# A change to a kernel

A Trainium2 kernel in Tile. Each change is traced through the code before it is run; then its result is given, and at the end why.

## The inputs

From the reference program:

~~~python
D_MODEL = 1024
BATCH = 1
SEQ = 512
DEPTH = 2
CHUNK = 64
QBLK = 128
POOL_WIDTH = D_MODEL
POOL_GROUPS = 4
POOL_GROUP = POOL_WIDTH // POOL_GROUPS
POOL_WINDOWS = (2, 4, 8, 16)
DIFF_QK_DIM = 128
DIFF_V_DIM = 2 * DIFF_QK_DIM
DIFF_HEADS = D_MODEL // DIFF_V_DIM
DIFF_QK_WIDTH = DIFF_HEADS * 2 * DIFF_QK_DIM
DIFF_V_WIDTH = DIFF_HEADS * DIFF_V_DIM
ROT_DIM = DIFF_QK_DIM // 4
ROPE_THETA = 500000.0
N_BRANCHES = 2
IN_WIDTH = POOL_WIDTH + 2 * DIFF_QK_WIDTH + DIFF_V_WIDTH + N_BRANCHES * D_MODEL
FFN_HIDDEN = -(-8 * D_MODEL // (3 * 256)) * 256
NORM_EPS = 1e-6
kernel_name = "hybrid_pool_diffattn_gated_block"
_drawn_inputs = setup_inputs
def setup_inputs(seed: int = 0) -> dict:
    key = jax.random.key(seed)
    ks = jax.random.split(key, 16)
    f32 = jnp.float32
    nrm = lambda k, shp, std: jax.random.normal(k, shp, f32) * std
    return {
        "x": jax.random.normal(ks[0], (BATCH, SEQ, D_MODEL), f32),
        "norm1_g": 1.0 + nrm(ks[1], (DEPTH, D_MODEL), 0.02),
        "w_in": nrm(ks[2], (DEPTH, D_MODEL, IN_WIDTH), D_MODEL ** -0.5),
        "q_norm_g": 1.0 + nrm(ks[3], (DEPTH, DIFF_QK_DIM), 0.02),
        "k_norm_g": 1.0 + nrm(ks[4], (DEPTH, DIFF_QK_DIM), 0.02),
        "lam_q1": nrm(ks[5], (DEPTH, DIFF_QK_DIM), 0.1),
        "lam_k1": nrm(ks[6], (DEPTH, DIFF_QK_DIM), 0.1),
        "lam_q2": nrm(ks[7], (DEPTH, DIFF_QK_DIM), 0.1),
        "lam_k2": nrm(ks[8], (DEPTH, DIFF_QK_DIM), 0.1),
        "subln_g": 1.0 + nrm(ks[9], (DEPTH, DIFF_V_DIM), 0.02),
        "pool_w": nrm(ks[10], (DEPTH, POOL_GROUPS, POOL_GROUP, POOL_GROUP), POOL_GROUP ** -0.5),
        "pool_scale": 1.0 + nrm(ks[11], (DEPTH, POOL_WIDTH), 0.02),
        "w_out": nrm(ks[12], (DEPTH, D_MODEL, D_MODEL), D_MODEL ** -0.5),
        "norm2_g": 1.0 + nrm(ks[13], (DEPTH, D_MODEL), 0.02),
        "w_ffn_in": nrm(ks[14], (DEPTH, D_MODEL, 2 * FFN_HIDDEN), D_MODEL ** -0.5),
        "w_ffn_out": nrm(ks[15], (DEPTH, FFN_HIDDEN, D_MODEL), FFN_HIDDEN ** -0.5),
    }
def setup_inputs(seed=0):
    import zlib
    import numpy as np
    out = dict(_drawn_inputs(seed))
    spreads = {}
    factors = {'q_norm_g': 6.743,
     'k_norm_g': 6.864,
     'lam_k2': 4.866,
     'subln_g': 5.255,
     'pool_scale': 4.975,
     'norm2_g': 3.154}
    for name, (base, spread) in spreads.items():
        noise = np.random.default_rng([zlib.crc32(name.encode()), seed]).standard_normal(out[name].shape)
        drawn = base * np.exp(spread * noise) if base else spread * noise
        out[name] = __import__('jax').numpy.asarray(drawn.astype(out[name].dtype))
    for name, factor in factors.items():
        out[name] = (out[name] * factor).astype(out[name].dtype)
    return out
~~~

## The kernel

This version passes the check below. Parts that the changes do not touch are left out, as marked.

~~~python
import heapq
import math
from contextlib import ExitStack
import concourse.bass as bass
import concourse.tile as tile
from concourse import mybir
from concourse.masks import make_identity
from concourse._compat import with_exitstack
F32 = mybir.dt.float32
F32R = mybir.dt.float32r
BF16 = mybir.dt.bfloat16
AF = mybir.ActivationFunctionType
ALU = mybir.AluOpType
AX = mybir.AxisListType
PSUM = bass.MemoryType.PSUM
P = 128
D = 1024
S = 512
L = 2
NT = S // P
KD = D // P
QK = 128
VD = 256
CHUNK = 64
ROT = 32
HALF = ROT // 2
THETA = 500000.0
FF = 2816
EPS = 1e-6
WINDOWS = (2, 4, 8, 16)
MASKED = -3.0e38
RAWS, SPLITS = 7, 6
WARM = 8
GROUPS = (0, 4, 8, 12, 16)
PRODUCTS = (1, 4, 5, 6, 2, 7, 3)
LOADS = {1: (0, 0), 4: (1, 4), 5: (1, 0), 2: (0, 4)}
UNITS = {(0, 2): [(-1, 0)], (0, 7): [(-1, 1)], (0, 3): [(-1, 2)], (1, 1): [(-1, 3)],
         (1, 7): [(0, 0)], (1, 3): [(0, 1)], (2, 1): [(0, 2)], (2, 4): [(0, 3)],
         (2, 7): [(1, 0)], (2, 3): [(1, 1)], (3, 1): [(1, 2)], (3, 4): [(1, 3)],
         (3, 7): [(2, 0)], (3, 3): [(2, 1)], (4, 1): [(2, 2)], (4, 7): [(2, 3)]}
ODD = 20
HIDDEN_AT = {ODD: ("m",), 0: ("mj", "u"), 4: ("pr", "m"), 8: ("mj", "u"), 12: ("pr", "m"), 16: ("mj", "u")}
R_QG, R_LAM = 0, 256
ORDER = (3, 2, 1, 0)
SCORE_WAIT, PROB_WAIT, AV_WAIT, NORM_WAIT, MERGE_WAIT = 33600, 25200, 11400, 15000, 15000
QK_AWAY, SCORE_AWAY, PROB_AWAY, AV_AWAY, MERGE_AWAY = 28000, 26000, 32000, 18000, 24000
NORMED, ROTATED, JOINED, GATED, SUMMED, GATE = 7200, 2400, 2400, 4800, 9600, 2400
HIDDEN_DELAYS = (26000, 28000), (8000, 14000)
def weight_plan():
    plan = []
    def block(name, layer, cols, k0=0, k1=KD):
        for k in range(k0, k1, 2):
            plan.append((name, layer, (k, k + 1), cols))
    def span(*parts):
        return [c for a, n in parts for c in range(a, a + n)]
    def qk(j):
        return span((1024 + 256 * j, 256), (2048 + 256 * j, 256))
    def vg(j):
        return span((3072 + 256 * j, 256), (5120 + 256 * j, 256))
    def ug(j):
        return span((256 * j, 256), (4096 + 256 * j, 256))
    def gate_up(f):
        return span((P * f, 256), (FF + P * f, 256))
    for layer in range(L):
        for i, j in enumerate(ORDER):
            block("w_in", layer, qk(j))
            if i >= 2:
                for cb in range(2):
                    k = 2 * ORDER[i - 2]
                    block("w_out", layer, span((512 * cb, 512)), k, k + 2)
            block("w_in", layer, vg(j))
            if i:
                block("w_in", layer, ug(ORDER[i - 1]))
        block("w_in", layer, ug(ORDER[3]))
        ks = [2 * j + a for j in ORDER[2:] for a in range(2)]
        for d in range(4):
            plan.append(("w_out", layer, ks, span((P * d, P), (P * (d + 4), P))))
        for k in range(4):
            plan.append(("w_ffn_in", layer, (k, k + 4), gate_up(ODD)))
        def out(f0, pairs):
            for i in pairs:
                plan.append(("w_ffn_out", layer, range(f0, f0 + 4), span((256 * i, 256))))
        def quarter(f0, side, k0, h):
            plan.append(("w_ffn_in", layer, (k0 + 2 * h, k0 + 2 * h + 1), gate_up(f0 + 2 * side)))
        for g, f0 in enumerate(GROUPS):
            for n in PRODUCTS:
                for h in range(2 if n in LOADS else 0):
                    quarter(f0, *LOADS[n], h)
                for source, i in UNITS.get((g, n), ()):
                    if source < 0:
                        if not i % 2:
                            block("w_ffn_out", layer, span((256 * i, 512)), ODD, ODD + 2)
                    else:
                        out(GROUPS[source], (i,))
        out(GROUPS[-2], range(4))
        out(GROUPS[-1], range(4))
    return plan
# ... lines 98 to 108 left out
):
    nc = tc.nc
    const = ctx.enter_context(tc.tile_pool(name="const", bufs=1))
    sb = ctx.enter_context(tc.tile_pool(name="sb", bufs=1))
    ps = ctx.enter_context(tc.tile_pool(name="ps", bufs=1, space=PSUM))
    hbm = ctx.enter_context(tc.tile_pool(name="hbm", bufs=1, space=bass.MemoryType.DRAM))
    def mm_ps():
        return ps.tile([P, 512], F32, name="mm", tag="mm", bufs=8)
    s_ps = tr_ps = mm_ps
    const.tile([P, 32], F32, name="pad")
    ident = const.tile([P, P], F32, name="ident")
    tab = const.tile([P, 2 * NT * ROT + 4 * 16], F32, name="tab")
    mhalf = const.tile([P, 4], F32, name="mhalf")
    scale = const.tile([P, 3 * L * KD + 4 * L], F32, name="scale")
    lam_tile = const.tile([P, 3 * L], F32, name="lam")
    neglam = [lam_tile[:, i:i + 1] for i in range(L)]
    l2s = [lam_tile[:, L + 2 * i:L + 2 * i + 2] for i in range(L)]
    cos_t = tab[:, :NT * ROT].rearrange("p (t r) -> p t r", t=NT)
    sin_t = tab[:, NT * ROT:2 * NT * ROT].rearrange("p (t r) -> p t r", t=NT)
    inv_t = tab[:, 2 * NT * ROT:].rearrange("p (j c) -> p j c", j=4)
    for tag, width, bufs in (("ss", 1, 4), ("r", 4, 4), ("ss4", 4, 4), ("st", 2, 4), ("mx", 2, 4), ("rc", 2, 4), ("sso", 1, 4),
                             ("head", 16, 2), ("stats", 24, 2)):
        sb.tile([P, width], F32, name=tag, tag=tag, bufs=bufs)
    sb.tile([P, 4, 4, ROT], F32, name="m12", tag="m12")
    halves = [sb.tile([P, 2, S], F32, name=f"res{i}", tag=f"res{i}") for i in range(KD // 2)]
    res = [halves[d // 2][:, d % 2, :] for d in range(KD)]
    lams = [sb.tile([P, 2, 2, QK], F32, name="lv", tag="up", bufs=2) for i in range(L)]
    sb.tile([P, 16 + S], F32, name="us", tag="us", bufs=2)
    def spread(row):
        return row.partition_broadcast(P)
    rotary, rms_rows = {}, {}
    def gain_column(layer, i):
        k = 3 * L * KD + 4 * layer + i
        return scale[:, k:k + 1]
    def head_gains(layer):
        g = sb.tile([P, 2, S], F32, name="hg", tag="hg")
        rms_rows[layer] = g[:, 1, :]
        cs, sn = rotary[layer] = [g[:, 0, i * VD:(i + 1) * VD].rearrange("p (a t r) -> p a t r", a=2, t=NT) for i in range(2)]
        row = sb.tile([P, 2, ROT], F32, name="gr", tag="m12")
        for a in range(2):
            nc.sync.dma_start(row[:, a, :], spread(rows[layer][R_QG + QK * a:R_QG + QK * a + ROT]))
        for a in range(2):
            def times(to, table, gains):
                nc.gpsimd.tensor_tensor(to, table, gains.unsqueeze(1).broadcast_to(list(table.shape)), op=ALU.mult)
# ... lines 153 to 158 left out
    def lambdas():
        for layer in range(L):
            lam_init = 0.8 - 0.6 * math.exp(-0.3 * layer)
            lv, nl = lams[layer], neglam[layer]
            lp = sb.tile([P, 2, QK], F32, name="lp", tag="qn", bufs=3)
            nc.vector.tensor_mul(lp, lv[:, :, 0, :], lv[:, :, 1, :])
            l2 = l2s[layer]
            nc.vector.tensor_reduce(l2, lp, axis=AX.X, op=ALU.add)
            nc.scalar.activation(l2, l2, AF.Exp)
            nc.vector.tensor_sub(nl, l2[:, 1:2], l2[:, 0:1])
            nc.vector.tensor_scalar_add(nl, nl, -lam_init)
    plan = weight_plan()
    at = [0]
    transfers = []
    def split(hi, lo, src):
        return nc.scalar.copy(hi, src), nc.vector.tensor_sub(lo, src, hi.bitcast(F32))
    def split_half(hi, lo, src):
        half = nc.scalar.activation(hi, src, AF.Copy, scale=0.5)
        return half, nc.vector.scalar_tensor_tensor(lo, src, 0.5, hi.bitcast(F32), op0=ALU.mult, op1=ALU.subtract)
    def loaded():
        i = at[0]
        at[0] += 1
        raw = sb.tile([P, 2, 512], F32, name="raw", tag="raw", bufs=RAWS)
        transfers.append(nc.sync.dma_start(raw.rearrange("p a b -> p (a b)"), wts[i]))
        return raw, i
    made = [None, None]
    def parts(raw, piece_no=None):
        hi = sb.tile([P, 2, 512], F32R, name="whi", tag="whi", bufs=SPLITS)
        lo = sb.tile([P, 2, 512], F32R, name="wlo", tag="wlo", bufs=SPLITS)
        if piece_no is None:
            made[:] = split(hi, lo, raw)
        else:
            nc.scalar.copy(hi, raw)
            made[0] = nc.scalar.activation(lo, raw, AF.Copy, scale=-1.0)
            nc.gpsimd.dma_start(lo.rearrange("p a b -> p (a b)"), wts[piece_no], accum_op=ALU.add)
        return hi, lo
    def rows_of(pair, n=2):
        hi, lo = (x.rearrange("p a b -> p (a b)").rearrange("p (k c) -> p k c", k=n) for x in pair)
        return [(hi[:, k, :], lo[:, k, :]) for k in range(n)]
    def piece(n=2, by_dma=False):
        raw, i = loaded()
        return rows_of(parts(raw, i if by_dma else None), n)
    def wblock(n):
        return [pair for _ in range(n // 2) for pair in piece()]
    clock = [0]
    waiting = []
    count = [0]
    running = [False]
    def later(delay, what):
        heapq.heappush(waiting, (clock[0] + delay, count[0], what))
        count[0] += 1
    def after(delay, what):
        if delay:
            later(delay, what)
        else:
            what()
    def run_due(done=None):
        if running[0]:
            return
        running[0] = True
        while waiting and (waiting[0][0] <= clock[0] if done is None else not done()):
            heapq.heappop(waiting)[2]()
        running[0] = False
        assert done is None or done()
    chain = [None]
    def chained():
        return tc.issue_after(chain[0].ins) if chain[0] is not None else ExitStack()
    def three(acc, a, b, start, stop):
        (ah, al), (bh, bl) = a, b
        check = dict(skip_group_check=True)
        nc.tensor.matmul(acc, lhsT=ah, rhs=bh, start=start, stop=False, **check)
        nc.tensor.matmul(acc, lhsT=ah, rhs=bl, start=False, stop=False, **check)
        last = nc.tensor.matmul(acc, lhsT=al, rhs=bh, start=False, stop=stop, **check)
        clock[0] += 3 * 512
        return last
    def in_turn(acc, pairs, start=True, stop=True):
        for i, (a, b) in enumerate(pairs):
            run_due()
            with chained() if not i else ExitStack():
                last = three(acc, a, b, start and not i, stop and i == len(pairs) - 1)
        chain[0] = last
    def product(acc, pairs):
        n = len(pairs)
        for i, ((ah, al), (bh, bl)) in enumerate(pairs):
            run_due()
            nc.tensor.matmul(acc, lhsT=ah, rhs=bh, start=i == 0, stop=False)
            nc.tensor.matmul(acc, lhsT=ah, rhs=bl, start=False, stop=False)
            last = nc.tensor.matmul(acc, lhsT=al, rhs=bh, start=False, stop=i == n - 1)
            clock[0] += 3 * acc.shape[-1]
        return last
    def transpose(dst, src):
        nc.tensor.transpose(dst, src, ident)
        clock[0] += 2 * P
    def turned(src, n, tag=None, bufs=1, near=None, wait=0):
        if near is None:
            near = sb.tile([P, n * P], F32, name="near", tag=tag, bufs=bufs)
        away = hbm.tile([P, n * P], F32, name="away", tag="away", bufs=8)
        nc.vector.transpose(near.rearrange("p (c k j) -> p k c j", c=4, k=n), src.rearrange("p (k c i) -> p k c i", k=n, c=4))
        nc.sync.dma_start(away, near)
        def back():
            for c in range(4):
                nc.sync.dma_start(
                    near[32 * c:32 * (c + 1), :].rearrange("i (q r) -> i q r", q=4),
                    away.rearrange("(q i) (c r) -> c i q r", q=4, c=4)[c])
        def back_behind():
            with tc.issue_after(transfers[-1].ins):
                back()
        if wait:
            later(wait, back_behind)
        else:
            back()
        return near.rearrange("p (q k j) -> p k q j", q=4, k=n)
    def squares_of(x):
        return x.rearrange("p k (q j) -> p k q j", q=4)
    def rsqrt_mean(ss, n, width, times=(1.0,), eps=None):
        r = sb.tile([P, width], F32, name="r", tag="r", bufs=4)
        part = width // len(times)
        for i, f in enumerate(times):
            cs = slice(i * part, (i + 1) * part)
            e = EPS / (f * f) if eps is None else eps[i]
            nc.vector.tensor_scalar(r[:, cs], ss[:, cs], 1.0 / (n * f * f), e, op0=ALU.mult, op1=ALU.add)
        nc.gpsimd.tensor_tensor(r, r, mhalf[:, :width], op=ALU.pow)
        return r
    def small(name, width=1):
        return sb.tile([P, width], F32, name=name, tag=name, bufs=4)
    ready = set()
    def need(*keys):
        run_due(lambda: all(k in ready for k in keys))
    def gain(i, k):
        return scale[:, L * KD + i * KD + k:L * KD + i * KD + k + 1]
    def new_xT():
        xh = sb.tile([P, KD, S], F32R, name="xh", tag="xh")
        xl = sb.tile([P, KD, S], F32R, name="xl", tag="xl")
        return xh, xl
    def pair(name, tag, n):
        return [sb.tile([P, n, S], F32R, name=name + part, tag=tag, bufs=2) for part in "hl"]
    def rotate(qn, t, layer):
        cs, sn = rotary[layer]
        both = sb.tile([P, 4, 4, ROT], F32, name="m12", tag="m12")
        def by(to, x, table):
            to, x = (v.rearrange("p (a h) r -> p a h r", a=2) for v in (to, x))
            nc.vector.tensor_mul(to, x, table.unsqueeze(2).broadcast_to(list(x.shape)))
        m1, m2 = both[:, 0], both[:, 1]
        by(m1, qn[:, :, :ROT], cs[:, :, t, :])
        for a in range(2):
            b = (1 - a) * HALF
            here = slice(a * HALF, (a + 1) * HALF)
            by(m2[:, :, here], qn[:, :, b:b + HALF], sn[:, :, t, here])
        nc.vector.tensor_add(qn[:, :, :ROT], m1, m2)
    def token(t):
        return slice(t * P, (t + 1) * P)
    nc.scalar.dma_start(scale, scales)
    cold = sb.tile([P, 512], BF16, name="cold", tag="mt", bufs=3)
    nc.vector.memset(cold, 0.0)
    loaded_table = sb.tile([P, 1], F32, name="table", tag="sso", bufs=4)
# ... lines 314 to 317 left out
    for _ in range(WARM):
        nc.tensor.matmul(warm, lhsT=cold[:, :P], rhs=cold, start=True, stop=True)
    xh, xl = new_xT()
    wraws = [sb.tile([P, 4, 512], F32, name="raw4", tag="qk", bufs=2) for _ in range(2)]
    first_acc = [tr_ps(), tr_ps(), s_ps(), s_ps()]
    squares = [None]
    ones = const.tile([P, 1], F32, name="ones")
    nc.vector.memset(ones, 1.0)
    stats = [None]
    folded = [None]
    def square_pair(src, n=2):
        sq = sb.tile([P, 2, S], F32, name="sq", tag="mj", bufs=2)
        if n == 1:
            nc.scalar.activation(sq, src[0], AF.Square)
        else:
            for a in range(2):
                nc.scalar.activation(sq[:, a, :], src[a], AF.Square)
        if squares[0] is None:
            squares[0] = sq
        else:
            nc.vector.tensor_add(squares[0], squares[0], sq)
    def token_stats(full, bank=mm_ps):
        st = sb.tile([P, 6, NT], F32, name="stats", tag="stats", bufs=2)
        stats[0] = st
        sq = sb.tile([P, S], F32, name="sq2", tag="ta", bufs=2)
        folded[0] = nc.vector.tensor_add(sq, squares[0][:, 0, :], squares[0][:, 1, :])
        squares[0] = None
        ss = bank()[:, :NT]
        for t in range(NT):
            nc.tensor.matmul(ss[:, t:t + 1], lhsT=sq[:, token(t)], rhs=ones, start=True, stop=True)
        nc.vector.tensor_scalar(st[:, 0, :], ss, 1.0 / D, EPS, op0=ALU.mult, op1=ALU.add)
        nc.gpsimd.tensor_tensor(st[:, 1, :], st[:, 0, :], mhalf, op=ALU.pow)
# ... lines 350 to 355 left out
    def first_step(i):
        xr = halves[i]
        wr = wraws[i // 2][:, i % 2 * 2:(i % 2 + 1) * 2, :]
        hi = sb.tile([P, 2, 512], F32R, name="whi", tag="whi", bufs=SPLITS)
        lo = sb.tile([P, 2, 512], F32R, name="wlo", tag="wlo", bufs=SPLITS)
        assert at[0] == i
        at[0] += 1
        for ks in (slice(0, 1), slice(1, 2)) if not i else (slice(0, 2),):
            for to, src in ((wr, wts), (xr, x_t)):
                nc.sync.dma_start(to[:, ks, :], src[i].rearrange("p (a s) -> p a s", a=2)[:, ks, :])
        for ks in ((slice(0, 1), slice(1, 2)) if not i else (slice(0, 2),)):
            with ExitStack() as behind:
                if ks.start:
                    behind.enter_context(tc.issue_after(made.ins))
                if i or ks.start:
                    split(hi[:, ks, :], lo[:, ks, :], wr[:, ks, :])
                else:
                    nc.scalar.copy(hi[:, 0, :], wr[:, 0, :])
# ... lines 374 to 386 left out
    def first_products(t, steps):
        for k, wh, wl in steps:
            ah, al = xh[:, k, token(t)], xl[:, k, token(t)]
            nc.tensor.matmul(first_acc[t], lhsT=ah, rhs=wh, start=not k, stop=False)
            nc.tensor.matmul(first_acc[t], lhsT=ah, rhs=wl, start=False, stop=False)
            nc.tensor.matmul(first_acc[t], lhsT=al, rhs=wh, start=False, stop=k == KD - 1)
            clock[0] += 3 * 512
    steps = [first_step(i) for i in range(KD // 2)]
    k, wh, wl = steps[0][0]
    for a, b in ((xh, wh), (xl, wh), (xh, wl)):
        for t in range(NT):
            nc.tensor.matmul(first_acc[t], lhsT=a[:, 0, token(t)], rhs=b, start=a is xh and b is wh, stop=False)
    clock[0] += 3 * NT * 512
    for step in steps[0][1:] + steps[1]:
        for t in range(NT):
            first_products(t, [step])
    nc.sync.dma_start(tab, tables)
    head_gains(0)
    def spread_rms(layer):
        row = tr_ps()
        for t in range(NT):
            transpose(row[:, token(t)], stats[0][:, 1, t:t + 1].broadcast_to([P, P]))
        nc.scalar.copy(rms_rows[layer], row)
    for layer in range(L):
        lam_init = 0.8 - 0.6 * math.exp(-0.3 * layer)
        if layer:
            head_gains(layer)
        later(81600, lambda layer=layer: spread_rms(layer))
        def x_tok(t):
            return [(xh[:, k, token(t)], xl[:, k, token(t)]) for k in range(KD)]
        def x_all(t0=0, t1=NT):
            return [(xh[:, k, t0 * P:t1 * P], xl[:, k, t0 * P:t1 * P]) for k in range(KD)]
        def cut(pairs, c0, c1):
            return [(h[:, c0:c1], l[:, c0:c1]) for h, l in pairs]
        def attention(j, before, then):
            if before is not None:
                need(*((layer, before, "s", t) for t in range(NT)))
            at_start = not layer and j == ORDER[0]
            roomy = layer and j == ORDER[0]
            norm_eps = {}
            qh, ql = pair("q", "qk", 4)
            mj = sb.tile([P, 2, S], F32, name="mj", tag="mj", bufs=2)
            def v_at(v, t):
                return v[:, t // 2, t % 2 * VD:(t % 2 + 1) * VD]
            def turn(t, qn):
                if at_start:
                    tp = tr_ps()
                    for h in range(4):
                        transpose(tp[:, h * P:(h + 1) * P], qn[:, h, :])
                    into, src = [x[:, :, token(t)] for x in (qh, ql)], tp.rearrange("p (h c) -> p h c", h=4)
                else:
                    into, src = [squares_of(x[:, :, token(t)]) for x in (qh, ql)], qn
                nc.scalar.activation(src[:, :2], src[:, :2], AF.Copy, scale=gain_column(layer, 0))
                split(*into, src)
                later(SCORE_WAIT if at_start else SCORE_AWAY, lambda: scores(t))
            def scores(t):
                width = (t + 1) * P
                pr = sb.tile([P, 2, S], F32, name="pr", tag="m" if at_start and t > 1 else "pr", bufs=2)
                prob = [pr[:, c, :width] for c in range(2)]
                st = small("st", 2)
                mx = small("mx", 2)
                for c in range(2):
                    sc = s_ps()
                    product(sc[:, :width], [(
                        (qh[:, c, token(t)], ql[:, c, token(t)]), (qh[:, 2 + c, :width], ql[:, 2 + c, :width]))])
                    nc.vector.memset(sc[:CHUNK, width - CHUNK:width], MASKED)
                    nc.vector.tensor_reduce(mx[:, c:c + 1], sc[:, :width], axis=AX.X, op=ALU.max, negate=True)
                    nc.scalar.activation(prob[c], sc[:, :width], AF.Exp, bias=mx[:, c:c + 1], accum_out=st[:, c:c + 1])
                norm_eps[j, t] = rc = small("rc", 2)
                def joined():
                    nc.vector.reciprocal(rc[:, 1:2], st[:, 1:2])
                    nc.vector.scalar_tensor_tensor(rc[:, 0:1], rc[:, 1:2], st[:, 0:1], neglam[layer], op0=ALU.mult, op1=ALU.mult)
                    nc.vector.scalar_tensor_tensor(prob[0], prob[1], rc[:, 0:1], prob[0], op0=ALU.mult, op1=ALU.add)
                    nc.scalar.activation(rc[:, 1:2], st[:, 0:1], AF.Square, scale=EPS ** 0.5 / (1.0 - lam_init))
                    if at_start:
                        later(PROB_WAIT + (4000 if t == NT - 1 else 0) - JOINED, lambda: turn_prob(t, prob[0]))
                    else:
                        near = turned(prob[0], t + 1, *(("ta", 2) if roomy else ()), near=None if roomy else prob[1])
                        later(PROB_AWAY - JOINED, lambda: turn_prob(t, near))
                    ready.add((layer, j, "s", t))
                after(JOINED, joined)
            def turn_prob(t, pr):
                if at_start:
                    tp = tr_ps()
                    for k in range(t + 1):
                        transpose(tp[:, token(k)], pr[:, token(k)])
                if at_start and t % 2:
                    ah, al = (sb.tile([P, S], F32R, name="a" + p, tag="u", bufs=2) for p in "hl")
                elif roomy and t % 2:
                    both = sb.tile([P, 2, S], F32R, name="a", tag="m", bufs=2)
                    ah, al = both[:, 0, :], both[:, 1, :]
                else:
                    ah, al = (sb.tile([P, S], F32R, name="a" + p, tag="a" + p) for p in "hl")
                width = (t + 1) * P
                if at_start:
                    split(ah[:, :width], al[:, :width], tp[:, :width])
                else:
                    split(*(squares_of(x[:, :width].rearrange("p (k c) -> p k c", c=P)) for x in (ah, al)), pr)
                later(AV_WAIT if at_start else AV_AWAY, lambda: weighted(t, ah, al))
            def weighted(t, ah, al):
                if (layer, j, "v", t) not in ready:
                    later(2400, lambda: weighted(t, ah, al))
                    return
                o = mm_ps()[:, :VD]
                product(o, [((ah[:, token(k)], al[:, token(k)]), (v_at(vh, k), v_at(vl, k))) for k in range(t + 1)])
                ss = small("sso")
                m = sb.tile([P, VD], F32, name="mt", tag="mt", bufs=3)
                nc.scalar.activation(m, o, AF.Square, accum_out=ss)
                r = rsqrt_mean(ss, VD, 1, (1.0 - lam_init,), [norm_eps[j, t][:, 1:2]])
                def gated():
                    nc.vector.scalar_tensor_tensor(m, o, r, tb[t // 2][:, t % 2, :], op0=ALU.mult, op1=ALU.mult)
                    ready.add((layer, j, "o", t))
                    if at_start:
                        later(MERGE_WAIT - GATED, lambda: turn_out(t, m))
                    else:
                        near = turned(m, 2, "mt", 3)
                        later(MERGE_AWAY - GATED, lambda: turn_out(t, near))
                after(GATED, gated)
            def turn_out(t, m):
                if at_start:
                    tp = tr_ps()
                    for a in range(2):
                        transpose(tp[:, a * P:(a + 1) * P], m[:, a * P:(a + 1) * P])
                    into, src = mj[:, :, token(t)], tp[:, :VD].rearrange("p (a c) -> p a c", a=2)
                else:
                    into, src = squares_of(mj[:, :, token(t)]), m
                for a in range(2):
                    nc.scalar.activation(into[:, a], src[:, a], AF.Copy, scale=gain_column(layer, 2 + a))
                ready.add((layer, j, "mj", t))
            if not at_start:
                w = wblock(KD)
            held = []
            def evicted(t, acc):
                qn = sb.tile([P, 4, QK], F32, name="qn", tag="qn", bufs=3)
                ss = small("ss4", 4)
                for h in range(4):
                    nc.scalar.activation(qn[:, h, :], acc[:, h * QK:(h + 1) * QK], AF.Square, accum_out=ss[:, h:h + 1])
                r = rsqrt_mean(ss, QK, 4, (QK ** -0.5, 1.0), [stats[0][:, i, t:t + 1] for i in (3, 4)])
                def normed():
                    for h in range(4):
                        nc.scalar.activation(qn[:, h, :], acc[:, h * QK:(h + 1) * QK], AF.Copy, scale=r[:, h:h + 1])
                    after(ROTATED, rotated)
                def rotated():
                    rotate(qn, t, layer)
                    tag = ("us", 2) if roomy and t % 2 else ("qn", 3)
                    near = qn if at_start else turned(qn.rearrange("p h c -> p (h c)"), 4, *tag)
                    later((17400 + 5700 * t if at_start else QK_AWAY) - NORMED - ROTATED, lambda: turn(t, near))
                after(NORMED, normed)
            for t in range(NT):
                if at_start:
                    acc = first_acc[t]
                    first_products(t, steps[2])
                    if t == 1:
                        token_stats(True)
                        evicted(*held.pop())
                    first_products(t, steps[3])
                    if not t:
                        held.append((t, acc))
                        continue
                else:
                    acc = mm_ps()
                    product(acc, list(zip(x_tok(t), w)))
                    if layer and j == ORDER[0] and t < 2:
                        held.append((t, acc))
                        if not t:
                            continue
                        token_stats(True, s_ps)
                        evicted(*held.pop(0))
                evicted(t, acc)
                if t == 1 and then is not None:
                    then()
            if before is not None:
                need(*((layer, before, "o", t) for t in range(NT)))
            vh, vl = pair("v", "v", 2)
            tb = [sb.tile([P, 2, VD], F32, name="tb", tag="tb", bufs=2) for _ in range(2)]
            with tc.issue_after(folded[0].ins) if at_start else ExitStack():
                w = wblock(KD)
            if at_start:
                with tc.issue_after(transfers[-1].ins):
                    for i in range(L):
                        nc.sync.dma_start(lams[i].rearrange("p a b c -> p (a b c)"), spread(rows[i][R_LAM:R_LAM + 4 * QK]))
            for t in range(NT):
                acc = mm_ps()
                product(acc, list(zip(x_tok(t), w)))
# ... lines 571 to 576 left out
                ready.add((layer, j, "v", t))
                if at_start and t == 1:
                    lambdas()
            return mj
        def pool_weights(j):
            raw = sb.tile([P, 2, VD], F32, name="pwr", tag="raw", bufs=RAWS)
            nc.scalar.dma_start(raw.rearrange("p a b -> p (a b)"), pool_w[layer, j])
            both = sb.tile([P, 2, 2, VD], F32R, name="pw", tag="pw")
            hi, lo = both[:, 0], both[:, 1]
            split(hi, lo, raw)
            return [(hi[:, a, :], lo[:, a, :]) for a in range(2)]
        def windowed(j, c, acc, uh, ul):
            window = WINDOWS[j]
            up = sb.tile([P, 16 + S], F32, name="up", tag="up", bufs=2)
# ... lines 591 to 593 left out
            while step < window:
                cur = sb.tile([P, 16 + S], F32, name="us", tag="us", bufs=2)
# ... lines 596 to 598 left out
            head = sb.tile([P, 16], F32, name="head", tag="head", bufs=2)
# ... lines 600 to 603 left out
            def rounded():
                split(uh[:, c, :], ul[:, c, :], prev[:, 16:])
                ready.add((layer, j, "u", c))
            after(SUMMED, rounded)
        def merged(j, mj, mh, ml):
# ... lines 609 to 616 left out
            for c in range(2):
                acc = mm_ps()
                product(acc, list(zip(cut(w, VD + c * P, VD + (c + 1) * P), x_all())))
                ta = sb.tile([P, S], F32, name="ta", tag="ta", bufs=2)
                nc.vector.tensor_mul(ta, acc, rms_rows[layer])
                gates.append(ta)
                def bent(c=c, ta=ta):
                    nc.scalar.activation(ta, ta, AF.Tanh, scale=0.5)
                    ready.add((layer, j, "g", c))
                after(GATE, bent)
            need(*((layer, j, "mj", t) for t in range(NT)), *((layer, j, x, c) for x in "ug" for c in range(2)))
            for c in range(2):
                y = mm_ps()
                product(y, list(zip(cut(pw, c * P, (c + 1) * P), [(uh[:, a, :], ul[:, a, :]) for a in range(2)])))
                ta = gates[c]
                k = KD * layer + 2 * j + c
                nc.vector.scalar_tensor_tensor(ta, ta, 1.0, y, op0=ALU.add, op1=ALU.mult)
                nc.vector.scalar_tensor_tensor(ta, ta, scale[:, k:k + 1], mj[:, c, :], op0=ALU.mult, op1=ALU.add)
                split_half(mh[:, c, :], ml[:, c, :], ta)
        def add_out(d, acc, cs=slice(0, S)):
            return nc.vector.tensor_add(res[d][:, cs], acc, res[d][:, cs])
        def cols(pairs, i):
            return cut(pairs, i * P, (i + 1) * P)
        class Sets:
            def __init__(self):
                self.xh, self.xl = new_xT()
                self.raw = []
                self.made = {}
            def put(self, i):
                g = [gain(2 * layer + 1, d) for d in (i, i + 4)]
                raw = sb.tile([P, 2, S], F32, name="xg", tag=("u", "pr")[i // 2], bufs=2)
                self.raw.append(raw)
                for a in range(2):
                    nc.scalar.activation(raw[:, a, :], res[i + 4 * a], AF.Copy, scale=g[a])
                hi, lo = ([x[:, i, :], x[:, i + 4, :]] for x in (self.xh, self.xl))
                for a in range(2):
                    split(hi[a], lo[a], raw[:, a, :])
                square_pair([res[i], res[i + 4]])
            def sums(self):
                t1 = [sb.tile([P, 4, VD], F32R, name="xt" + p, tag="v", bufs=2) for p in "hl"]
                two = [sb.tile([P, 2, 4, VD], F32R, name="xr" + p, tag="qk", bufs=2) for p in "hl"]
                left, right = slice(0, VD), slice(VD, S)
                for i, raw in enumerate(self.raw):
                    a, b = raw[:, 0, :], raw[:, 1, :]
                    nc.vector.tensor_sub(a[:, left], a[:, right], a[:, left])
                    split(t1[0][:, i, :], t1[1][:, i, :], a[:, left])
                for i, raw in enumerate(self.raw):
                    a, b = raw[:, 0, :], raw[:, 1, :]
                    nc.vector.tensor_sub(a[:, right], b[:, right], a[:, right])
                    nc.vector.tensor_sub(b[:, right], b[:, right], a[:, left])
                    split(two[0][:, 0, i, :], two[1][:, 0, i, :], b[:, right])
                    nc.vector.tensor_sub(b[:, left], b[:, left], b[:, right])
                self.made = {5: t1, 6: [x[:, 0] for x in two], 7: [x[:, 1] for x in two]}
            def third(self):
                for i, raw in enumerate(self.raw):
                    split(*(x[:, i, :] for x in self.made[7]), raw[:, 0, VD:])
            def fourth(self):
                for i, raw in enumerate(self.raw):
                    split(self.xh[:, i, VD:], self.xl[:, i, VD:], raw[:, 1, :VD])
            def of(self, n):
                if n in self.made:
                    return self.made[n]
                ks, cs = {1: (0, 0), 2: (4, 0), 3: (4, VD), 4: (0, VD)}[n]
                return [x[:, ks:ks + 4, cs:cs + VD] for x in (self.xh, self.xl)]
        def project_out(j):
            w = []
            for d in range(KD):
                if not d % 4:
                    w = piece()
                acc = mm_ps()
                product(acc, [(cols(w, d % 4)[a], (ms[j][0][:, a, :], ms[j][1][:, a, :])) for a in range(2)])
                add_out(d, acc)
        def last_out(x):
            for i in range(4):
# ... lines 691 to 694 left out
                if not i:
                    for a in range(2):
                        in_turn(accs[a], pairs[a][:2], stop=False)
                for a in range(2):
                    in_turn(accs[a], pairs[a][0 if i else 2:], i > 0)
# ... lines 700 to 702 left out
        class Hidden:
            def __init__(self, f0, tag):
                self.f0 = f0
                self.parts = [sb.tile([P, 2, 2, VD], F32R, name="f" + p, tag=tag, bufs=2) for p in "hl"]
                self.h = {}
                for i in range(2):
                    hidden[f0 + i] = [x[:, :, i, :] for x in self.parts]
            def put(self, half, t, gate, up):
                if half not in self.h:
                    self.h[half] = sb.tile([P, 2, 2, P], F32, name="h", tag="tb", bufs=2)
                h = self.h[half]
                n = 2 * half + t
                th = sb.tile([P, VD], F32, name="th", tag="mt", bufs=3)
# ... lines 716 to 719 left out
                if t:
                    back, done = HIDDEN_DELAYS[self.f0 >= GROUPS[-1] and self.f0 < ODD]
                    near = turned(h.rearrange("p i t c -> p (i t c)"), 4, ("up", "us")[half], 2, wait=back)
                    later(back + done, lambda: self.back(half, near))
            def back(self, half, near):
                with tc.issue_after(made[0].ins), tc.issue_after(made[1].ins):
                    split(*(squares_of(x[:, half].rearrange("p i c -> p (i c)").rearrange("p (k c) -> p k c", c=P))
                            for x in self.parts), near)
                ready.add((layer, self.f0, half))
        def odd_group(x):
            to = Hidden(ODD, *HIDDEN_AT[ODD])
            w = [piece(2, k % 2 > 0) for k in range(4)]
            accs = [mm_ps(), mm_ps(), tr_ps(), tr_ps()]
            for k in range(4):
                for t in range(NT):
                    in_turn(accs[t], [((x.xh[:, k + 4 * a, token(t)], x.xl[:, k + 4 * a, token(t)]), w[k][a])
                                      for a in range(2)], not k)
                if not k:
                    x.sums()
            x.fourth()
            token_stats(False)
            for t in range(NT):
                to.put(t // 2, t % 2, accs[t][:, :VD], accs[t][:, VD:])
        def out_unit(d, w, f0, n, end=False):
            need(*((layer, f, half) for f in range(f0, f0 + n, 2) for half in range(2)))
            spans = [slice(0, S)] if not end or d < KD - 1 else [slice(0, VD), slice(VD, S)]
            for cs in spans:
                acc = mm_ps()
                if len(spans) == 1:
                    into = acc.rearrange("p (a b) -> p a b", a=2)
                    moving = [hidden[f] for f in range(f0, f0 + n)]
                else:
                    acc = acc[:, :VD]
                    into = acc
                    moving = [[x[:, cs.start // VD, :] for x in hidden[f]] for f in range(f0, f0 + n)]
                in_turn(into, list(zip(w, moving)))
                add_out(d, acc, cs)
                if end:
                    nc.sync.dma_start(out[d][:, cs], res[d][:, cs])
        odd_piece = [None]
        def odd_units(i):
            if not i % 2:
                odd_piece[0] = piece()
            for a in range(2):
                out_unit(2 * i + a, cols(odd_piece[0], 2 * (i % 2) + a), ODD, 2)
        def pair_units(f0, i, end=False):
            w = piece(4)
            for a in range(2):
                out_unit(2 * i + a, cols(w, a), f0, 4, end)
        def group(g, x):
            f0 = GROUPS[g]
            to = [Hidden(f0 + 2 * i, HIDDEN_AT[f0][i]) for i in range(2)]
            sets, raws = {}, {}
            a, b, c = [s_ps() for _ in range(2)], None, [tr_ps() for _ in range(2)]
            def temp(tag, bufs=1):
                return sb.tile([P, 512], F32, name="c" + tag, tag=tag, bufs=bufs)
            def prepare(n):
# ... lines 777 to 783 left out
                for h in range(2):
# ... lines 785 to 788 left out
                    elif n == 6:
                        made_of = sb.tile([P, 2, 512], F32, name="s2", tag=("pw", "hg")[h])
# ... lines 791 to 798 left out
                    sets[n].append(parts(made_of))
            def multiply(n, to, start=True):
                xs = x.of(n)
                for h in range(2):
                    w = rows_of(sets[n][h])
                    for t in range(2):
                        in_turn(to[t], [(tuple(p[:, 2 * h + k, token(t)] for p in xs), w[k]) for k in range(2)],
                                start and not h)
            x1, x2, x4 = [None] * 2, [None] * 2, [None] * 2
            for n in PRODUCTS:
                prepare(n)
# ... lines 810 to 813 left out
                for t in range(2):
                    if n == 1:
                        x1[t] = temp("ta", 2)
                        nc.scalar.copy(x1[t], a[t])
                    elif n == 4:
                        x4[t] = temp(*(("qn", 3), ("m12",))[t])
                        nc.scalar.copy(x4[t], b[t])
                    elif n == 6:
                        x2[t] = temp("qn", 3)
                        nc.vector.tensor_add(x2[t], b[t], x1[t])
                    elif n == 2:
                        to[0].put(0, t, a[t][:, :VD], a[t][:, VD:])
                    elif n == 7:
                        nc.vector.tensor_add(x1[t], b[t], x1[t])
                        c22 = temp(("ah", "al")[t])
                        nc.vector.tensor_add(c22, c[t], x1[t])
                        to[1].put(1, t, c22[:, :VD], c22[:, VD:])
# ... lines 831 to 833 left out
                if n == 7:
                    for t in range(2):
                        nc.vector.tensor_add(x4[t], x4[t], x1[t])
                        to[1].put(0, t, x4[t][:, :VD], x4[t][:, VD:])
                if n == 5 and not g:
                    x.third()
                for source, i in UNITS.get((g, n), ()):
# ... lines 841 to 844 left out
        def next_x(i):
            nonlocal xh, xl
            if not i:
                xh, xl = new_xT()
            for d in (2 * i, 2 * i + 1):
                g = gain(2 * layer + 2, d)
                nc.scalar.activation(xh[:, d, :], res[d], AF.Copy, scale=g)
                nc.vector.scalar_tensor_tensor(xl[:, d, :], res[d], g, xh[:, d, :].bitcast(F32), op0=ALU.mult, op1=ALU.subtract)
            square_pair([res[2 * i], res[2 * i + 1]])
        ms, mjs = {}, {}
        def mix(i):
            j = ORDER[i]
            if i == 2:
                need(*((layer, ORDER[3], "s", t) for t in range(NT)))
                ms[j] = pair("m", "qk", 4)
            else:
                ms[j] = pair("m", "m", 2)
            merged(j, mjs[j], *ms[j])
        for i, j in enumerate(ORDER):
            then = (lambda: project_out(ORDER[i - 2])) if i >= 2 else None
            mjs[j] = attention(j, ORDER[i - 1] if i else None, then)
            if i:
                mix(i - 1)
        mix(3)
        sets_of_x = Sets()
        chain[0] = None
        last_out(sets_of_x)
        odd_group(sets_of_x)
# ... lines 873 to 876 left out
        for i in range(4):
            pair_units(GROUPS[-1], i, layer == L - 1)
            if layer < L - 1:
                next_x(i)
    assert at[0] == len(plan) and not waiting
def constants():
    import numpy as np
# ... lines 884 to 888 left out
    def by_token(a):
        return a.reshape(NT, P, ROT).transpose(1, 0, 2).reshape(P, NT * ROT)
# ... lines 891 to 895 left out
def kernel(**inputs):
# ... lines 897 to 920 left out
    args = [nc.dram_tensor(k, v.shape, mybir.dt.from_np(v.dtype), kind="ExternalInput").ap() for k, v in arrays.items()]
    args.append(nc.dram_tensor("out_0", (KD, P, S), F32, kind="ExternalOutput").ap())
# ... lines 923 to 927 left out
~~~

## The check

Each version is built for the chip and then run in the instruction-level simulator with its race detector on. The run must end, and the outputs must be finite and agree with the reference within bounds. A version can fail by a data race, a semaphore race, a deadlock, NaN or inf, wrong values, a read of memory that it has not written, or a refusal by the build. The simulator fills memory that was never written with NaN and refuses most reads of bytes that still belong to an earlier tile. Tile gives a tile its slot at its first write; tiles of one tag take their slots in the order in which the code first writes them, while other ready work may be reordered; a deadlock over slots is found when the kernel is built.

## Change 1, to the kernel above

~~~diff
--- before.py
+++ after.py
@@ -42,9 +42,10 @@
 HIDDEN_AT = {ODD: ("m",), 0: ("mj", "u"), 4: ("pr", "m"), 8: ("mj", "u"), 12: ("pr", "m"), 16: ("mj", "u")}
 R_QG, R_LAM = 0, 256
 ORDER = (3, 2, 1, 0)
-SCORE_WAIT, PROB_WAIT, AV_WAIT, NORM_WAIT, MERGE_WAIT = 33600, 25200, 11400, 15000, 15000
+SCORE_WAIT, PROB_WAIT, AV_WAIT = 33600, 25200, 11400
 QK_AWAY, SCORE_AWAY, PROB_AWAY, AV_AWAY, MERGE_AWAY = 28000, 26000, 32000, 18000, 24000
 NORMED, ROTATED, JOINED, GATED, SUMMED, GATE = 7200, 2400, 2400, 4800, 9600, 2400
+EARLY_BACK = 9600
 HIDDEN_DELAYS = (26000, 28000), (8000, 14000)
 def weight_plan():
     plan = []
@@ -429,7 +430,7 @@
             def v_at(v, t):
                 return v[:, t // 2, t % 2 * VD:(t % 2 + 1) * VD]
             def turn(t, qn):
-                if at_start:
+                if at_start and t < 2:
                     tp = tr_ps()
                     for h in range(4):
                         transpose(tp[:, h * P:(h + 1) * P], qn[:, h, :])
@@ -458,18 +459,13 @@
                     nc.vector.scalar_tensor_tensor(rc[:, 0:1], rc[:, 1:2], st[:, 0:1], neglam[layer], op0=ALU.mult, op1=ALU.mult)
                     nc.vector.scalar_tensor_tensor(prob[0], prob[1], rc[:, 0:1], prob[0], op0=ALU.mult, op1=ALU.add)
                     nc.scalar.activation(rc[:, 1:2], st[:, 0:1], AF.Square, scale=EPS ** 0.5 / (1.0 - lam_init))
-                    if at_start:
-                        later(PROB_WAIT + (4000 if t == NT - 1 else 0) - JOINED, lambda: turn_prob(t, prob[0]))
-                    else:
-                        near = turned(prob[0], t + 1, *(("ta", 2) if roomy else ()), near=None if roomy else prob[1])
-                        later(PROB_AWAY - JOINED, lambda: turn_prob(t, near))
+                    near = turned(prob[0], t + 1, *(("ta", 2) if roomy else ()), near=None if roomy else prob[1],
+                                  wait=EARLY_BACK * at_start)
+                    wait = PROB_WAIT + (4000 if t == NT - 1 else 0) if at_start else PROB_AWAY
+                    later(wait - JOINED, lambda: turn_prob(t, near))
                     ready.add((layer, j, "s", t))
                 after(JOINED, joined)
             def turn_prob(t, pr):
-                if at_start:
-                    tp = tr_ps()
-                    for k in range(t + 1):
-                        transpose(tp[:, token(k)], pr[:, token(k)])
                 if at_start and t % 2:
                     ah, al = (sb.tile([P, S], F32R, name="a" + p, tag="u", bufs=2) for p in "hl")
                 elif roomy and t % 2:
@@ -478,10 +474,7 @@
                 else:
                     ah, al = (sb.tile([P, S], F32R, name="a" + p, tag="a" + p) for p in "hl")
                 width = (t + 1) * P
-                if at_start:
-                    split(ah[:, :width], al[:, :width], tp[:, :width])
-                else:
-                    split(*(squares_of(x[:, :width].rearrange("p (k c) -> p k c", c=P)) for x in (ah, al)), pr)
+                split(*(squares_of(x[:, :width].rearrange("p (k c) -> p k c", c=P)) for x in (ah, al)), pr)
                 later(AV_WAIT if at_start else AV_AWAY, lambda: weighted(t, ah, al))
             def weighted(t, ah, al):
                 if (layer, j, "v", t) not in ready:
@@ -496,20 +489,11 @@
                 def gated():
                     nc.vector.scalar_tensor_tensor(m, o, r, tb[t // 2][:, t % 2, :], op0=ALU.mult, op1=ALU.mult)
                     ready.add((layer, j, "o", t))
-                    if at_start:
-                        later(MERGE_WAIT - GATED, lambda: turn_out(t, m))
-                    else:
-                        near = turned(m, 2, "mt", 3)
-                        later(MERGE_AWAY - GATED, lambda: turn_out(t, near))
+                    near = turned(m, 2, "mt", 3, wait=EARLY_BACK * at_start)
+                    later(MERGE_AWAY - GATED, lambda: turn_out(t, near))
                 after(GATED, gated)
             def turn_out(t, m):
-                if at_start:
-                    tp = tr_ps()
-                    for a in range(2):
-                        transpose(tp[:, a * P:(a + 1) * P], m[:, a * P:(a + 1) * P])
-                    into, src = mj[:, :, token(t)], tp[:, :VD].rearrange("p (a c) -> p a c", a=2)
-                else:
-                    into, src = squares_of(mj[:, :, token(t)]), m
+                into, src = squares_of(mj[:, :, token(t)]), m
                 for a in range(2):
                     nc.scalar.activation(into[:, a], src[:, a], AF.Copy, scale=gain_column(layer, 2 + a))
                 ready.add((layer, j, "mj", t))
@@ -529,7 +513,8 @@
                 def rotated():
                     rotate(qn, t, layer)
                     tag = ("us", 2) if roomy and t % 2 else ("qn", 3)
-                    near = qn if at_start else turned(qn.rearrange("p h c -> p (h c)"), 4, *tag)
+                    plain = at_start and t < 2
+                    near = qn if plain else turned(qn.rearrange("p h c -> p (h c)"), 4, *tag, wait=EARLY_BACK * at_start)
                     later((17400 + 5700 * t if at_start else QK_AWAY) - NORMED - ROTATED, lambda: turn(t, near))
                 after(NORMED, normed)
             for t in range(NT):
~~~

### Trace

**1. Hunks in order.**
- Constants: `NORM_WAIT` and `MERGE_WAIT` go, `EARLY_BACK = 9600` comes.
- `turn`: PE transposes (`tr_ps`, tag mm) remain only for t = 0 and 1 of the first attention. t = 2 and 3 read a `near` in 32-blocks.
- `joined`: the first attention also calls `turned`, with near = `prob[1]` and wait 9600.
- `turn_prob`: its PE transposes and mm bank go, and the blocked `split` serves every case.
- `gated`: it always allocates a `near` of tag "mt" (3 slots) and uses `MERGE_AWAY`.
- `turn_out`: its PE transposes go.
- `rotated`: t = 2 and 3 allocate a `near` of tag "qn" (3 slots) with wait 9600.

**2. Names and types.** Do the deleted constants have readers left? The printed uses of `MERGE_WAIT` are removed, and none of `NORM_WAIT` is printed. `at_start` is a bool, so `wait` is 9600 or 0, and 0 takes the old immediate `back()`. In `joined`, `roomy` is 0 in layer 0, so near = `prob[1]`, last read by the `scalar_tensor_tensor` just before. Its width (t+1)*128 divides as c=4, k=t+1, j=32. The split's two sides are both [128, t+1, 4, 32]. The operands are legal.

**3. `transfers[-1]` on an empty list?** `first_step` prints no append. The list fills in `loaded()`, first called by the v-weights `wblock(KD)`. `first_products` has no `run_due`, so no `rotated` or `back_behind` runs before that. Four transfers exist by then.

**4. Is `back` emitted before its reader?** Dues measured from the `turned` call are: rotated t=2, 9600 against 19200; t=3, 9600 against 24900; prob, 9600 against 22800; m, 9600 against 19200. `run_due` pops by due time even under `need`, so back comes first. Its edge is to an already emitted weight load that needs raw slots freed by splits, not this `near`.

**5. Tag qn.** First writes run qn0, qn1, qn2, qn3, near2, near3, lp. qn3 takes the slot freed by `turn(0)`, and near2 takes the one freed by `turn(1)`. The DVE transpose into near2 then frees qn2 for near3. Neither `turn(0)` nor `turn(1)` depends on a later qn tile, because both keep `near = qn`. No cycle arises here.

**6. The clock through the first attention.** It is 24576 before the loop. `evicted` is called for t = 0..3 at 33792, 36864, 43008 and 49152, so `normed` is due at 40992, 44064, 50208 and 56352. The v products start at 49152, at 1536 per pair.
- `rotated` runs at 52224, 52224, 53760 and 59904.
- `turn(0)` runs at 61440 and adds 1024; scores(0) is due 96064.
- `turn(1)` runs at 67072 and adds 1024; scores(1) is due 101696.
- `turn(2)` runs at 74240 with no PE work; scores(2) is due 107840.
- `turn(3)` runs at 84992; scores(3) is due 118592.
- scores(0) runs at 97280 and adds 768; joined(0) is due 100448. The v loop ends at 101120.

Lines 571 to 576 are left out; this count assumes that they add no clock.

**7. `need(... "s" ...)` at 101120.** Pops by due:
- joined(0): turn_prob(0) due 123920.
- scores(1), clock 102656; joined(1): turn_prob(1) due 125456.
- spread_rms (due 106176), clock 103680.
- scores(2), clock 105984; joined(2): turn_prob(2) due 128784.
- the three backs; scores(3), clock 109056; joined(3): turn_prob(3) due 135856.

**8. The qk products of the next head, from 109056.** `turn_prob` no longer adds PE time. It runs at 124416, 125952 and 129024 for t = 0, 1, 2, so `weighted` is due at 135816, 137352 and 140424.
- At 136704 weighted(0) pops: m0 is written by `nc.scalar.activation(m, o, AF.Square...)`, clock 137472, gated(0) due 142272.
- weighted(1) pops in the same pass: m1 written, clock 139008, gated(1) due 143808.
- At 140544 weighted(2) pops: m2 written, clock 142848, gated(2) due 147648.
- Only now is gated(0), due 142272, popped.

The next head's own turns come no earlier than about 149000, so they do not alter this.

**9. What does tag mt hold then?** It has three slots. `cold` is done after the warm-up. The first-write order is m0, m1, m2, near0, then near1 and so on. Can near0 get a slot? m0 is released only after its last reader, which is `nc.vector.transpose(near..., src...)` with near0 as the output: that instruction needs the slot before it can free m0. m1 is released by the transpose into near1, and m2 by the one into near2. Both outputs are first written after near0 in the same tag. All three slots therefore wait on near0, and near0 waits on one of them. The cycle is closed, and no reordering of other ready work opens it.

**10. Did the old form hold a cycle here?** m0, m1 and m2 were read by PE transposes into mm banks in `turn_out`, which took no mt slot. Any of them could be released for m3. The removed block is thus what let three live m tiles stand together.

**11. Is the step 8 order fragile?** The facts needed are weighted(2) at 140424 and gated(0) at 142272, a gap of 1848. `run_due` is not re-entered inside `weighted` because `running[0]` is true, and the heap pops by due time. The v-ready test closes too, since each v key is added in the v loop. The order stands.

**12. Remaining places.** `away` is allocated with `bufs=8` in the DRAM pool `hbm`. Back 1 is dependent only on its own store, and no cycle is seen there. PSUM use only falls. The back DMAs overwrite `near` after the store that reads it; Tile tracks both accesses, so no race is seen. The pr and m tiles of tags "pr" and "m" are freed by splits that need no tile of those tags. `squares_of(mj[:, :, token(t)])` is [128, 2, 4, 32], the same as near.

**13. Weighing.** Values and access order look right wherever the transfers can complete. The one fault found is structural: gated(0) of the first attention asks for a fourth mt tile while m0, m1 and m2 each wait for such a tile to be released. It does not depend on engine timing and would be met while the build allocates slots. The forecast is a deadlock over tag mt, found at build time.

Verdict before the run: it deadlocks (chance of passing: 4 in 100).

### Result

The version deadlocked.

~~~text
DeadlockException: Deadlock detected!
Tile us_1402 (needed by I-1403, InstMemset from kernel.py::581) is waiting for a slot of tag 'us' (without tag= or offset=, a tile's tag is its name) of pool 'sb' (bufs=2); all of that tag's slots are held by us_1396, us_1399.
Tile up_2328 (needed by I-2329, InstMemset from kernel.py::576) is waiting for a slot of tag 'up' (without tag= or offset=, a tile's tag is its name) of pool 'sb' (bufs=2); all of that tag's slots are held by up_1393, up_1465.
Tile near_876 (needed by I-878, InstStreamTranspose from kernel.py::257) is waiting for a slot of tag 'mt' of pool 'sb' (bufs=3); all of that tag's slots are held by mt_830, mt_847, mt_866.
Tile whi_1308 (needed by I-1310, InstTensorCopy from kernel.py::175) is waiting for a slot of tag 'whi' (without tag= or offset=, a tile's tag is its name) of pool 'sb' (bufs=6); all of that tag's slots are held by whi_1032, whi_1038, whi_1044, whi_1050, whi_1296, whi_1302.
Tile raw_1807 (needed by I-1808, InstDMACopy from kernel.py::183) is waiting for a slot of tag 'raw' (without tag= or offset=, a tile's tag is its name) of pool 'sb' (bufs=7); all of that tag's slots are held by raw_1306, raw_1312, raw_1628, raw_1634, raw_1640, raw_1646, raw_1752.
If the tiles on a line above must be live at the same time, raise bufs= for their tag or give some of them another tag.
  line 908, in kernel: with tile.TileContext(nc) as tc:
~~~

## Trying a fix

Step 9 found this fault. `near_876` is its near0, whose first write `I-878` waits on tag `mt` with bufs=3; `mt_830`, `mt_847` and `mt_866` are m0, m1 and m2. The `us`, `up`, `whi` and `raw` lines are likely work stalled behind it.

~~~diff
--- before.py
+++ after.py
@@ -490,5 +490,5 @@
                     nc.vector.scalar_tensor_tensor(m, o, r, tb[t // 2][:, t % 2, :], op0=ALU.mult, op1=ALU.mult)
                     ready.add((layer, j, "o", t))
-                    near = turned(m, 2, "mt", 3, wait=EARLY_BACK * at_start)
+                    near = turned(m, 2, *(("ta", 2) if at_start else ("mt", 3)), wait=EARLY_BACK * at_start)
                     later(MERGE_AWAY - GATED, lambda: turn_out(t, near))
                 after(GATED, gated)
~~~

The first attention's nears take the two `ta` slots, free after `token_stats`, so each transpose can release its m; 256 columns fit tiles of 512, adding no space. near2 and near3 must wait for `turn_out(0)` and `turn_out(1)`, whose copies need neither. The gates take `ta` only after all four nears. The risk is a hidden second cycle, through `away` or the weight loads that the returns follow; none is found in the count, so passing is likely. Chance of passing: 80 in 100.

The patched version passed the check.

The run confirms that moving the first attention's nears to tag `ta` removes the deadlock and that no second cycle stands behind it; the patched version was not run on a chip. The patch cures the fault for the check and keeps every part of the change. That `us`, `up`, `whi` and `raw` only followed partly rests on left-out lines.

## Why change 1 failed

The rule: slots of a tag go in first-write order, as stated under The check, and a slot is free only after its tile's last access, here its last reader. A last reader that itself first-writes a tile of the same tag therefore needs a free slot beside its source. Before the change the first attention's last readers of m were PE transposes into mm banks. In later heads most evictions lie 12288 or more apart against `GATED` 4800, which likely turns each m before three collect.

On a chip. The build stops while the instructions are being ordered, so no program exists and nothing reaches a chip.

The trace in hindsight. Steps 8 and 9 decided it and hold: the run of due times showing three m tiles before gated(0), then the closed wait on near0. The recount agrees: 24576 before the loop, 101120 after the v loop, 109056 after `need`, and the gap of 1848. Step 6 rested on left-out lines, and said so. Step 12 is wrong that a return depends only on its own store: `back_behind` also puts it behind the weight load emitted last, as step 4 says.

The failing build alone did not settle the `issue_after` edge of step 4 or the near tiles in tag qn of step 5. The patched version keeps both and passed, so neither deadlocks there; no run tested either alone.

To carry over. When a change replaces a reader that takes no slot with one that writes a new tile of its source's own tag, count by the due times how many sources are written before the first such reader; if they fill `bufs`, the build deadlocks.
